# A change to a kernel

A Trainium2 kernel in raw Bass. Each change is traced through the code before it is run; then its result is given, and at the end why.

## The inputs

From the reference program:

~~~python
D_MODEL = 1024
BATCH = 1
SEQ = 1024
DEPTH = 1
DEC_BATCH = 1
DEC_SEQ = 512
PAST_LEN = 128
D_MIX = D_MODEL
D_RWKV = D_MIX // 2
RWKV_HEAD = 64
RWKV_HEADS = D_RWKV // RWKV_HEAD
D_HGRN = D_MIX - D_RWKV
HGRN_HEAD = 128
HGRN_HEADS = D_HGRN // HGRN_HEAD
DECAY_LORA = 64
AAA_LORA = 64
GATE_LORA = 128
HGRN_CHUNK = 32
N_GROUPS = 4
EXPERTS_PER_GROUP = 8
N_EXPERTS = N_GROUPS * EXPERTS_PER_GROUP
TOP_K_IN_GROUP = 2
D_EXPERT = 512
MOE_BLOCK = 128
NORM_EPS = 1e-6
HGRN_NORM_EPS = 1e-5
LNX_EPS = RWKV_HEAD * 1e-5
C_R = 0
C_K = C_R + D_RWKV
C_V = C_K + D_RWKV
C_WD = C_V + D_RWKV
C_AD = C_WD + 2 * DECAY_LORA
C_GD = C_AD + 2 * AAA_LORA
C_RWKV_END = C_GD + GATE_LORA
C_Q = C_RWKV_END
C_F = C_Q + D_HGRN
C_I = C_F + 2 * D_HGRN
C_G = C_I + D_HGRN
D_IN = C_G + D_HGRN
kernel_name = "hymba_rwkv7_hgrn2_hmoe_encoder"
~~~

The reference program's inputs, by name, type and shape:

~~~text
x_prompt: float32 [1, 1024, 1024]
x_sample: float32 [1, 512, 1024]
norm1_w: float32 [1, 1024]
w_in: float32 [1, 1024, 4480]
mu_shift: float32 [1, 1920]
rwkv_w0: float32 [1, 2, 512]
rwkv_w2: float32 [1, 2, 64, 512]
rwkv_a0: float32 [1, 2, 512]
rwkv_a2: float32 [1, 2, 64, 512]
rwkv_g2: float32 [1, 128, 512]
rwkv_k_k: float32 [1, 512]
rwkv_k_a: float32 [1, 512]
rwkv_r_k: float32 [1, 8, 64]
rwkv_lnx_w: float32 [1, 512]
rwkv_lnx_b: float32 [1, 512]
hgrn_lb: float32 [2, 2, 512]
hgrn_gnorm_w: float32 [1, 128]
w_out: float32 [1, 1024, 1024]
norm2_w: float32 [1, 1024]
router_group_w: float32 [1, 1024, 4]
router_group_b: float32 [1, 4]
router_expert_w: float32 [1, 1024, 32]
router_expert_b: float32 [1, 32]
moe_w_gate: float32 [1, 32, 1024, 512]
moe_w_up: float32 [1, 32, 1024, 512]
moe_w_down: float32 [1, 32, 512, 1024]
final_norm_w: float32 [1024]
~~~

## The kernel

This version passes the check below. Parts that the changes do not touch are left out, as marked.

~~~python
from contextlib import ExitStack
import numpy as np
import concourse.bass as bass
from concourse import mybir
F32 = mybir.dt.float32
I32 = mybir.dt.int32
U32 = mybir.dt.uint32
ALU = mybir.AluOpType
ACT = mybir.ActivationFunctionType
AX_X = mybir.AxisListType.X
P = 128
D = 1024
# ... lines 13 to 15 left out
SPAN = 512
SPANS = T // SPAN
TILES = T // P
CH = 32
CHUNKS = T // CH
DR = 512
RH = 64
PAIRS = DR // P
# ... lines 24 to 36 left out
GATED = 2
COLS = [(h, q) for h in range(PAIRS) for q in range(4)] + [(h, 4) for h in range(GATED, PAIRS)]
TILES_P = SEQ_P // P
def mirror(t):
    return TILES_P - 1 - t if t < TILES_P else TILES_P + TILES - 1 - t
FINISHED = [t for c in range(TILES) for t in sorted({c, mirror(c)}) if max(t, mirror(t)) == c]
# ... lines 43 to 48 left out
    last = SEQ_P // CH - 1
    return last - c if c <= last else last + CHUNKS - c
WAY = (slice(None), slice(None, None, -1))
class Marks:
    def __init__(self, sem, names, base=0):
        self.sem, self.names, self.base, self.k = sem, names.split(), base, 0
    def inc(self, name):
        assert self.names[self.k] == name, (self.names[self.k], name)
        self.k = (self.k + 1) % len(self.names)
        return self.sem, 1
    def ago(self, name, step, back):
        return None if isinstance(step, int) and step < back else self.at(name, step - back)
    def at(self, name, step):
        return self.sem, step * len(self.names) + (self.base + self.names.index(name) + 1)
# ... lines 63 to 69 left out
    def full(self, key):
        return (self.made, self.use[key] + 1) if key in self.use else None
    def done(self, key):
        return (self.read, self.use[key] + 1) if key in self.use else None
class Kernel:
    def __init__(self, nc, args, outs, upto):
        self.nc, self.a, self.outs, self.upto = nc, args, outs, upto
        self.ctx = ExitStack()
        self.spent = []
    def sem(self, name):
        handle = self.nc.alloc_semaphore(name)
        self.spent.append(handle)
        return handle
# ... lines 83 to 122 left out
            self.unit = sb("unit", [P, NBLK + 4], I32)
# ... lines 124 to 153 left out
    def scan_tiles(self, sb, stage):
        G, NC = 2 * PAIRS, P // CH
# ... lines 156 to 158 left out
    def first_chunk(self, top):
        G = 2 * PAIRS
# ... lines 161 to 163 left out
    def x1_of(self, t):
        return self.y[:, :, t * P:(t + 1) * P]
# ... lines 166 to 170 left out
    def waits(self, eng, *waits):
        for w in waits:
            if w is not None:
                eng.wait_ge(*w)
# ... lines 175 to 206 left out
    def norm_and_project_rwkv(self):
# ... lines 208 to 210 left out
        at = [s * SPAN if s < SEQ_P // SPAN else s * SPAN + 2 for s in range(SPANS)]
        W = T + 2
        with ExitStack() as ctx:
            sb = lambda n, s, dt=F32: ctx.enter_context(nc.sbuf_tensor(n, s, dt))
            psum = lambda n: ctx.enter_context(nc.psum_tensor(n, [P, SPAN], F32))
# ... lines 216 to 225 left out
            RING, RING_S = 6, 4
# ... lines 227 to 240 left out
            four = ctx.enter_context(nc.psum_tensor("r_four", [P, 4, SPAN], F32))
# ... lines 242 to 245 left out
            ss, rs, nw = sb("n_ss", [P, TILES]), sb("n_rs", [P, TILES]), sb("n_w", [P, KT])
# ... lines 247 to 290 left out
            with nc.Block() as block:
# ... lines 292 to 398 left out
                def _(eng):
# ... lines 400 to 406 left out
                    def proj(g, q, only=range(SPANS)):
                        for s in only:
                            k = place(g, q, s)
                            if g == 0 and q == 0:
                                self.waits(eng, dve_t.at("turned", (s + 1) * SPAN // P - 1))
                            waits = [(w_loaded[q], g * 16 + 16)] if s == 0 else []
                            if k >= 3:
                                waits.append(act_ev.at(f"e{k - 3}", g))
                            elif g:
                                waits.append(act_ev.at(f"e{k + 6}", g - 1))
                            if waits:
                                self.hold_pe(eng, *waits)
                            for c in range(KT):
                                last = nc.tensor.matmul(pp[k % SPANS][:], wcol[q][:, c], self.hT[:, c, s * SPAN:(s + 1) * SPAN],
                                                        start=c == 0, stop=c == KT - 1)
                            last.then_inc(*pe_proj.inc(f"p{k}"))
                    def norm(v):
                        if v < NORMS:
                            self.waits(eng, act_norm.at("sq", v), dve_norm.ago("kk", v, 1))
                            for i in range(SPAN // P):
                                last = nc.tensor.matmul(pn[:, 2 * i:2 * i + 2], ksq[:, i * P:(i + 1) * P],
                                                        self.headsum[:, 0:P:RH], start=True, stop=True)
                            last.then_inc(*pe_norm.inc("ss"))
# ... lines 430 to 482 left out
                    def hgrn(n):
                        self.waits(eng, (self.h_w_loaded[0], 16), act_gate.at("gate", 3 + n))
                        for c in range(KT):
                            last = nc.tensor.matmul(pp[n][:], wcol[2][:, c], self.hT[:, c, n * SPAN:(n + 1) * SPAN],
                                                    start=c == 0, stop=c == KT - 1)
                        last.then_inc(self.h_units, 1)
                    def first():
                        for t in range(4):
                            turn_x(t)
                        for s in range(SPANS):
                            for q in range(3):
                                proj(0, q, (s,))
                                for t in range(2 * place(0, q, s) + 4, min(2 * place(0, q, s) + 6, TILES)):
                                    turn_x(t)
# ... lines 497 to 504 stand in the diff
                        for s in range(SPANS):
# ... lines 506 to 518 left out
                def _(eng):
# ... lines 520 to 532 left out
                    def evac(g, q, only=range(SPANS)):
                        for s in only:
                            k = place(g, q, s)
                            eng.wait_ge(*pe_proj.at(f"p{k}", g))
                            if s == 0 and g:
                                eng.wait_ge(*dve_mix.at(f"mixed{q}", g - 1))
                            nc.scalar.activation(raw[q][:, at[s] + 1:at[s] + 1 + SPAN], pp[k % SPANS][:], ACT.Copy
                                                 ).then_inc(*act_ev.inc(f"e{k}"))
# ... lines 541 to 619 left out
                    evac(1, 0)
                    evac(1, 1)
# ... lines 622 to 629 stand in the diff
                            aux(j, s, 3 * j + s == 0)
# ... lines 631 to 663 left out
                def _(eng):
# ... lines 665 to 712 left out
                    def norm_kk(v):
                        if v < NORMS:
                            j, s = divmod(v, SPANS)
                            self.waits(eng, pe_norm.at("turned", v), pool_aux.at("b1", v - SPANS) if v >= SPANS else None)
                            nc.vector.scalar_tensor_tensor(kk[:, s * SPAN:(s + 1) * SPAN],
                                                           mixed[(j + 1) % 2][0][:, at[s]:at[s] + SPAN], k_k[:, j:j + 1],
                                                           pn[:], ALU.mult, ALU.mult).then_inc(*dve_norm.inc("kk"))
# ... lines 720 to 769 left out
                    mix(1, 0, 1)
# ... lines 771 to 778 stand in the diff
                        for s in range(SPANS):
# ... lines 780 to 784 left out
    def mix_rwkv_project_hgrn(self, spent):
        nc = self.nc
        a_in = self.a
        G = 2 * PAIRS
        M = G // 2
        RING = 4
# ... lines 791 to 797 left out
        with ExitStack() as ctx:
            sb = lambda n, s, dt=F32: ctx.enter_context(nc.sbuf_tensor(n, s, dt))
            psum = lambda n, s: ctx.enter_context(nc.psum_tensor("m_ps_" + n, s, F32))
# ... lines 801 to 859 left out
            kq_stored, v_stored, g_stored, dc_stored = ([self.sem(f"h_{n}_stored{u}") for u in range(2)]
                                                        for n in ("kq", "v", "g", "dc"))
            pe_h = Marks(self.h_units, "unit")
# ... lines 863 to 868 stand in the diff
            dve_q = Marks(self.sem("h_dve_q"), "Q0 K0 Q1 K1 Q2 K2")
            FILLED = 3 + 5 * (P // CH) + 3
# ... lines 871 to 897 left out
            with nc.Block() as block:
# ... lines 899 to 918 left out
                def _(sp):
# ... lines 920 to 941 left out
                    def store_o(c):
                        self.waits(sp, act_c.at("O", c))
                        for d in range(2):
                            chunks = slice(c - 3, c + 1), slice(step_of(c), step_of(c - 3) + 1)
                            by_pos = self.ytok[d].rearrange("(c t) (pos n) -> t pos c n", t=CH, pos=2)[:, :, chunks[d]]
                            for pos in range(2):
                                sp.dma_start(by_pos[:, pos, WAY[d]], oacc[c // 4 % 2][quad[2 * pos + d]].rearrange(
                                    "t c w n -> t c (w n)")).then_inc(out_stored, 16)
# ... lines 950 to 999 left out
# ... lines 1000 to 1012 stand in the diff
                    units = [(d, i, w, c) for d in range(2) for i in range(2) for w in range(2) for c in range(2)]
                    by_turn = [(i, d, w, c) for i in range(2) for d in range(2) for w in range(2) for c in range(2)]
                    def project(it, lo, hi):
                        for p in range(sent(it, lo), sent(it, hi)):
# ... lines 1017 to 1029 left out
                            if c == 3 and COLS[ki][1] == 1:
                                self.waits(eng, act_h.at("unit", place(ki, si)))
                                for i in range(SPAN // P):
                                    last = nc.tensor.transpose(pp[1 - n % 2][:, i * P:(i + 1) * P],
# ... lines 1034 to 1042 stand in the diff
                            r, g = heads[c ^ w], 4 * d + 2 * i + w
                            last = nc.tensor.matmul(ps_s[heads[c], w, 2 * d + i], kb[a % 2][r, g], ar[a % RING][r, g],
                                                    start=True, stop=True)
                        last.then_inc(*pe_s.inc("S"))
                    def power(ps, u, i):
                        for j in range(PAIRS):
                            for q in quad:
# ... lines 1050 to 1054 left out
                                else:
                                    last = nc.tensor.matmul(ps[q, j, CH:2 * CH], pw[u][q, j], px[u][q, j, CH:],
# ... lines 1057 to 1062 stand in the diff
                                           for k in range(2)]:
# ... lines 1064 to 1124 left out
                def _(eng):
                    with nc.allow_non_contiguous_dma(reason="small weights, channel-major"):
                        for i, dst in ((0, lb0), (1, lb1)):
# ... lines 1128 to 1137 stand in the diff
                    def unit(k, s, turned):
                        h, q = COLS[k]
                        self.waits(eng, pe_h.at("unit", place(k, s, turned)))
                        src = pp[(SPANS * k + s) % 2][:]
                        if q == 0:
                            nc.scalar.activation(iraw[s][:], src, ACT.Copy).then_inc(*act_h.inc("unit"))
                        elif turned:
                            self.waits(eng, (v_stored[s % 2], 16 * 5 * (h * (2 - s % 2) + s // 2)))
                            nc.scalar.activation(vst[s % 2][:], src, ACT.Copy).then_inc(*act_h.inc("unit"))
                        elif q == 1:
                            self.waits(eng, dve_q.at(f"Q{s}", 2 * h - 1) if h else None)
                            nc.scalar.activation(qs[:, span(s)], src, ACT.Silu).then_inc(*act_h.inc("unit"))
                        elif q == 4:
                            self.waits(eng, (g_stored[s % 2], 16 * ((h - GATED) * (2 - s % 2) + s // 2)))
                            nc.scalar.activation(gst[s % 2][:], src, ACT.Silu).then_inc(*act_h.inc("unit"))
                        else:
                            m = 2 * h + q - 2
                            self.waits(eng, act_e.at(f"ek{s}", m - 2) if m >= 2 else None)
                            nc.scalar.activation(fl[m % 2][:, span(s)], src, ACT.Sigmoid).then_inc(*act_h.inc("unit"))
# ... lines 1157 to 1163 left out
                    def exps(m, s):
                        d, u = m % 2, (3 * m + s) % 2
                        self.waits(eng, dve_s.at(f"clamp{s}", m), (kq_stored[u], 16 * ((3 * m + s) // 2)))
                        rel = split(fl[m % 2][:, span(s)])
                        nc.scalar.activation(kqst[u][:, 1, WAY[d]], rel, ACT.Exp).then_inc(*act_e.inc(f"eq{s}"))
                        nc.scalar.activation(kqst[u][:, 0, WAY[d]], rel, ACT.Exp, scale=-1.0).then_inc(*act_e.inc(f"ek{s}"))
# ... lines 1170 to 1177 stand in the diff
                            self.waits(eng, pe_c.at("R", c))
                            nc.scalar.activation(rs[:].rearrange("p (i w) v -> p w i v", w=2), ps_ru, ACT.Copy
# ... lines 1180 to 1369 left out
    def routing_tiles(self, sb):
        NT = 2
# ... lines 1372 to 1378 left out
        self.cleared = self.sem("q_cleared")
# ... lines 1380 to 1383 left out
        self.elg, self.rest, self.cand = (sb("q_" + n, [P, NT, EG]) for n in ("elg", "rest", "cand"))
# ... lines 1385 to 1387 left out
        self.before = [sb(f"q_before{u}", [P, NT, NE]) for u in range(2)]
# ... lines 1389 to 1403 left out
        wide = lambda ap, n: ap.unsqueeze(2).broadcast_to((P, NT, n))
# ... lines 1405 to 1478 left out
        v.tensor_scalar(self.inv[:], self.e2[:], 1.0, None, ALU.add).then_inc(*dve.inc("add"))
# ... lines 1480 to 1505 left out
    def mix_hgrn_project_out(self):
        nc = self.nc
        a = self.a
        G = 2 * PAIRS
        NC = P // CH
        KY = 2 * PAIRS
        EPS_R, EPS_H, EPS_2 = RH * 1e-5, 1e-5, 1e-6
        ITEMS = PAIRS * SPANS
        UNITS = ITEMS + TILES
        LAST_PAIR = TILES // 2 - 1
        RING_B, RING_G, RING_X = 2, 2, 3
        EARLY = 6
        with ExitStack() as ctx:
            sb = lambda n, s, dt=F32: ctx.enter_context(nc.sbuf_tensor(n, s, dt))
            psum = lambda n, s: ctx.enter_context(nc.psum_tensor("o_ps_" + n, s, F32))
# ... lines 1521 to 1578 left out
            act_sq = Marks(self.sem("o_act_sq"), "sq")
            act_root = Marks(self.sem("o_act_root"), "root")
            dve_inv = Marks(self.sem("o_dve_inv"), "inv")
            dve_var = Marks(self.sem("o_dve_var"), "sumsq var")
# ... lines 1583 to 1591 stand in the diff
            is_r = lambda k: k < ITEMS
            span = lambda s: slice(s * SPAN, (s + 1) * SPAN)
            tile = lambda t: slice(t * P, (t + 1) * P)
            hgrn = lambda t: y[:, PAIRS:, tile(t)]
            gated_h = lambda n: bank_x.done(("wide", ITEMS + n))
# ... lines 1597 to 1604 left out
            def goes_to(c, d):
                t = mirror(c) if d else c
                return t, t < mirror(t) if d else t > mirror(t)
# ... lines 1608 to 1613 stand in the diff
            FIRST_OUT = [TILES_P, mirror(TILES_P), TILES_P + 1, mirror(TILES_P + 1)]
            def upper(n):
# ... lines 1616 to 1681 stand in the diff
                def run(name, *args):
# ... lines 1683 to 1712 stand in the diff
                    gap(c - 1, budget)
                    run("out", c, 0)
# ... lines 1715 to 1720 left out
                    if c + 2 < TILES:
                        run("prep", c + 2)
# ... lines 1723 to 1728 stand in the diff
            schedule(turn_k=lambda c, d: bank_k.claim(("t", c, d)), grow=lambda c, d: bank_k.claim(("kv", c, d)),
                     out=lambda c, d: bank_o.claim(("o", c, d)),
                     n_wide=lambda k: bank_x.claim(("wide", k)), turn=lambda n, h: bank_x.claim(("turn", n, h)),
                     routed=lambda n: bank_y.claim(("logits", n)),
                     rank=lambda g: bank_y.claim(("rank", g)))
            with nc.Block() as block:
# ... lines 1735 to 1767 left out
                        nc.gpsimd.tensor_tensor(rwkv(n), rwkv(n), by_k(x[:, 0:SPAN]), ALU.add).then_inc(*pool_x.inc("low"))
                        nc.gpsimd.tensor_tensor(upper(n), upper(n), by_k(x[:, SPAN:]), ALU.add).then_inc(*pool_x.inc("high"))
                    schedule(r_sum=r_sum, r_add=r_add, place=lambda g: self.scatter(pool, g))
                @block.sync
                def _(sp):
# ... lines 1773 to 1789 left out
                    def load_g(k):
# ... lines 1791 to 1793 left out
                        if is_r(k):
                            self.waits(sp, dve_r.ago("gated", k, RING_G))
                            for dst, src_of in ((bv, self.bonusv), (gt, self.rgate)):
                                sp.dma_start(by_k(dst[u][:]), src_of[:, :, tile(FINISHED[k])].rearrange("j p t -> p j t")
                                             ).then_inc(g_loaded[u], 16)
# ... lines 1799 to 1804 stand in the diff
                    def load_x(n):
                        if n < TILES:
                            u = n % RING_X
                            if n >= EARLY:
                                self.waits(sp, bank_x.full(("turn", n - RING_X, 1)), (h2_stored[u], n // RING_X * 16))
# ... lines 1810 to 1816 left out
                    def x1(n):
                        t = FINISHED[n]
                        self.waits(sp, dve_x.at("x1", n))
                        for r in (t, TILES) if n == 0 else (t,):
                            sp.dma_start(self.total[r * P:(r + 1) * P].rearrange("p (k n) -> p k n", k=KY), self.x1_of(t)
                                         ).then_inc(total_stored, 16)
# ... lines 1823 to 1878 left out
                def _(eng):
# ... lines 1880 to 1927 left out
                    def r_half(n, h):
                        if n == 0 and h == 1:
                            eng.wait_ge(wout_loaded[0], 16 * PAIRS)
                        self.waits(eng, dve_r.at("gated", n), act_r.ago(f"half{h}", n, 1))
                        for k in range(PAIRS):
                            last = nc.tensor.matmul(ps_out[:, h * SPAN:(h + 1) * SPAN], y[:, k, tile(FINISHED[n])],
                                                    wout[:, k, h * SPAN:(h + 1) * SPAN], start=k == 0, stop=k == PAIRS - 1)
# ... lines 1935 to 1949 stand in the diff
# ... lines 1950 to 1953 left out
                    def routed(n):
# ... lines 1955 to 1965 left out
                def _(eng):
# ... lines 1967 to 1975 left out
                    def n_sq(k):
                        self.waits(eng, dve_var.ago("sumsq", k, 2))
                        if is_r(k):
                            self.waits(eng, pool_sum.at("sum", k))
                            nc.scalar.activation(by_k(sq[k % 2][:]), rwkv(k), ACT.Square).then_inc(*act_sq.inc("sq"))
                        else:
# ... lines 1982 to 1988 stand in the diff
                    def n_wide(k):
                        if is_r(k):
                            self.waits(eng, bank_x.full(("wide", k)), (scales_loaded, 16 * 3))
# ... lines 1992 to 1999 left out
                    def x1(n):
                        self.waits(eng, dve_x.at("x1", n))
                        if n < RING_X:
                            self.waits(eng, pool_x.at("high", n + RING_X))
                        elif n < EARLY:
# ... lines 2005 to 2017 stand in the diff
                    nc.vector.memset(ps_s[:], 0.0).then_inc(cleared, 1)
                    nc.vector.memset(state[1], 0.0).then_inc(cleared, 1)
                    by_chunk = lambda ap: ap.rearrange("p g (n t) -> p g n t", t=CH)
                    def count():
                        self.waits(eng, self.index.at("made", 0))
                        nc.vector.tensor_copy(self.below[:], self.count_i[:]).then_inc(*self.index.inc("count"))
# ... lines 2024 to 2029 left out
# ... lines 2030 to 2045 stand in the diff
                                                decay[:, :, c * NC + 1:c * NC + 2].broadcast_to((P, G, CH)), ALU.mult
                                                ).then_inc(*dve_s.inc("k1"))
                        nc.vector.tensor_tensor(by_chunk(k2(c)), by_chunk(k[:, :, 0:2 * CH]),
                                                to2[:, :, c].unsqueeze(3).broadcast_to((P, G, 2, CH)), ALU.mult
                                                ).then_inc(*dve_s.inc("k2"))
# ... lines 2051 to 2058 stand in the diff
                            eng.wait_ge(filled, FILLED)
                        self.waits(eng, pe_s.at("S", c), bank_o.full(("o", c - 2, 1)))
# ... lines 2061 to 2074 left out
                    def out(c, d):
                        t, second = goes_to(c, d)
                        if second:
                            self.waits(eng, bank_o.full(("o", c, d)), bank_o.done(("o", mirror(c), 1 - d)))
                            nc.vector.tensor_tensor(hgrn(t), hgrn(t), ps_o[:], ALU.add).then_inc(bank_o.read, 1)
# ... lines 2080 to 2086 stand in the diff
                        nc.vector.tensor_scalar(r, r, 1.0 / width, small, ALU.mult, ALU.add).then_inc(*dve_var.inc("var"))
                    def n_inv(k):
# ... lines 2089 to 2107 left out
                        nc.vector.tensor_tensor(rwkv(k), rwkv(k), by_k(gt[u][:]), ALU.mult).then_inc(*dve_r.inc("gated"))
                    def n_wide(k):
                        if not is_r(k):
                            u, rows = k % RING_G, hgrn(FINISHED[k - ITEMS])
                            self.waits(eng, bank_x.full(("wide", k)), (scales_loaded, 16 * 3),
# ... lines 2113 to 2129 stand in the diff
                                                ).then_inc(*dve_t.inc("meansq"))
                    def h2n(n):
# ... lines 2132 to 2140 left out
                    def choose(g, part):
                        if part == 0:
                            self.waits(eng, bank_y.done(("logits", 2 * g + 1)))
# ... lines 2144 to 2151 stand in the diff
        NJ = (T - 1) // P
        with ExitStack() as ctx:
            sb = lambda n, s, dt=F32: ctx.enter_context(nc.sbuf_tensor("q_" + n, s, dt))
            part_i, even_i, limit_i = sb("part_i", [P, 1], I32), sb("even_i", [P, NBLK // 2], I32), sb("limit_i", [P, NJ], I32)
            part, even, limit = sb("part", [P, 1]), sb("even", [P, NBLK // 2]), sb("limit", [P, NJ])
# ... lines 2157 to 2159 left out
            which, begun_at, unit_f, rounds_f = (sb(n, [P, 1]) for n in ("which", "begun_at", "unit_f", "rounds_f"))
            begun = sb("begun", [P, NBLK // 2])
# ... lines 2162 to 2210 left out
                    v.tensor_copy(part[:], part_i[:]).then_inc(*dve.inc("part"))
# ... lines 2212 to 2228 left out
                    v.tensor_reduce(which[:], past[:], AX_X, ALU.add).then_inc(*dve.inc("which"))
# ... lines 2230 to 2236 left out
                    v.tensor_scalar(which[:], which[:], float(NE - 1), None, ALU.min).then_inc(*dve.inc("last"))
# ... lines 2238 to 2243 left out
                    v.tensor_scalar(begun[:], even[:], end[:, NE - 1:NE], None, ALU.is_lt).then_inc(*dve.inc("begun"))
# ... lines 2245 to 2281 left out
    def experts_and_final_norm(self):
        nc = self.nc
        with ExitStack() as ctx:
            sb = lambda n, s, dt=F32: ctx.enter_context(nc.sbuf_tensor("e_" + n, s, dt))
            psum = lambda n, w: ctx.enter_context(nc.psum_tensor("e_ps_" + n, [P, w], F32))
# ... lines 2287 to 2419 left out
                    def late(b, u, half):
                        self.hold_pe(eng, dve.at("hid", b), y_act(b - 1), y_dve(b - 1), (self.wd_loaded[u], half * 16 + 16))
                        for n in range(2):
                            for q in range(KD):
                                last = nc.tensor.matmul(ps_y[:, n * 512:(n + 1) * 512], hid[u][:, q * P:(q + 1) * P],
                                                        wd[u][:, q, n * 512:(n + 1) * 512],
                                                        start=q == 0, stop=q == KD - 1)
                        return last
# ... lines 2428 to 2528 left out
    arrays, args = {}, {}
# ... lines 2530 to 2532 left out
        args[name] = nc.dram_tensor(f"in_{name}_dram", arr.shape, mybir.dt.from_np(arr.dtype),
                                    kind="ExternalInput").ap()
# ... lines 2535 to 2538 left out
~~~

## The check

Each version is built for the chip and then run in the instruction-level simulator with its race detector on. The run must end, and the outputs must be finite and agree with the reference within bounds. A version can fail by a data race, a semaphore race, a deadlock, NaN or inf, wrong values, a read of memory that it has not written, or a refusal by the build. The simulator fills memory that was never written with NaN and refuses most reads of bytes that still belong to an earlier tile. The race detector takes semaphore waits and drains, with what follows from them, as order. Queue order serves between TensorE's matmuls and transposes, except in the row-tile case below; on another engine it does not order a compute instruction's write after an earlier compute instruction's read, whatever the distance. It also counts as data races, when nothing orders them, two engines on one PSUM bank and 32-partition quadrant, reads included; two matmuls from different row tiles of one tiling mode into one bank and quadrant; and two Pool instructions in which different Q7 cores both read or both write the same 16 partitions, the cores being counted from each operand's start partition. A wait on an engine's compute instruction covers its earlier compute instructions. Most reads of SBUF or PSUM bytes last written under another tensor's name are refused, padding included.

## Change 1, to the kernel above

~~~diff
--- before.py
+++ after.py
@@ -497,8 +497,9 @@
                         proj(1, 0)
                         proj(1, 1)
                         norm(0)
-                        proj(1, 2)
+                        proj(1, 2, (0, 1))
                         spread(0)
+                        proj(1, 2, (2,))
                         norm(1)
                     first()
                     for j in range(PAIRS):
@@ -622,8 +623,9 @@
                     norm_sq(0)
                     norm_root(0)
                     norm_wide(0)
-                    evac(1, 2)
+                    evac(1, 2, (0, 1))
                     norm_sq(1)
+                    evac(1, 2, (2,))
                     norm_root(1)
                     for j in range(PAIRS):
                         for s in range(SPANS):
@@ -771,8 +773,8 @@
                     mix(1, 1, 1)
                     norm_max(0)
                     norm_inv(0)
+                    norm_kk(0)
                     mix(1, 2, 1)
-                    norm_kk(0)
                     norm_max(1)
                     norm_inv(1)
                     for j in range(PAIRS):
@@ -863,6 +865,7 @@
             act_h = Marks(self.sem("h_act"), "unit")
             act_ln = Marks(self.sem("h_act_ln"), "ln0 ln1 ln2")
             act_e = Marks(self.sem("h_act_exp"), "eq0 ek0 eq1 ek1 eq2 ek2 dc")
+            self.gates_stored = [(g_stored[u], 16 * (2 - u) * (PAIRS - GATED)) for u in range(2)]
             dve_k = Marks(self.sem("h_dve_k"), "k0 k1 k2")
             dve_s = Marks(self.sem("h_dve_scan"), " ".join(
                 f"scan{s} rel{s} head{s} tail{s} clamp{s}" for s in range(3)) + " join")
@@ -1000,13 +1003,12 @@
                     for i in range(2):
                         sp.dma_start(kq_first[:, i], self.kq.rearrange("d j two p t -> p two (d j) t")[:, i, :, 0:P]
                                      ).then_inc(self.kq_loaded[0], 16)
+                    store_o(CHUNKS - 1)
                     for k, s, turned in done_in(CHUNKS + 1, 0, RATE):
                         store_unit(k, s, turned)
-                    store_o(CHUNKS - 1)
                     sp.wait_ge(out_stored, 16 * 4 * CHUNKS // 4)
                     for u in range(2):
                         sp.wait_ge(v_stored[u], 16 * 5 * (2 - u) * PAIRS)
-                        sp.wait_ge(g_stored[u], 16 * (2 - u) * (PAIRS - GATED))
                 @block.tensor
                 def _(eng):
                     heads = [slice(RH * h, RH * h + RH) for h in range(2)]
@@ -1034,9 +1036,8 @@
                                                                iraw[si][:, i * P:(i + 1) * P], self.ident[:])
                                 last.then_inc(*pe_h.inc("unit"))
                     def scores(a):
-                        if a == 0:
-                            eng.wait_ge(cleared, 1 + 2 * RING)
-                            eng.wait_ge(filled, FILLED)
+                        if a < RING:
+                            eng.wait_ge(cleared, 2 * a + 2)
                         self.waits(eng, (kb_loaded[a % 2], (a // 2 + 1) * 16), (ar_loaded[a % RING], (a // RING + 1) * 16),
                                    dve_a.ago("mask1", a, 1), act_a.ago("T0", a, 1))
                         for d, i, w, c in units:
@@ -1057,6 +1058,8 @@
                                                             start=True, stop=True)
                         return last
                     def right(c):
+                        if c == 0:
+                            eng.wait_ge(filled, FILLED)
                         self.waits(eng, dve_c.ago("state", c, 1), act_c.ago("O", c, 1),
                                    (v_loaded[c % 2], (c // 2 + 1) * V_LOADS), dve_a.at("mask1", c))
                         for i, w, d, k in [(i, w, d, k) for i in range(2) for w in range(2) for d in range(2)
@@ -1128,10 +1131,11 @@
                             for d in range(2):
                                 eng.dma_start(dst[:, d], a_in["hgrn_lb"][d, i].rearrange("(t p) -> p t", p=P)
                                              ).then_inc(params, 16)
+                    for s in range(2):
+                        nc.scalar.activation(iraw[s][:], pp[s][:], ACT.Copy).then_inc(*act_h.inc("unit"))
                     eng.wait_ge(setup, 1)
                     nc.scalar.activation(lb[:], lb0[:], ACT.Sigmoid).then_inc(setup, 1)
                     eng.wait_ge(setup, 4)
-                    eng.wait_ge(cleared, 1 + 2 * RING)
                     def rows(a, w):
                         nc.scalar.activation(kbt[a % RING][:, w::2], ps_s[:, w, :, 2 * CH:], ACT.Copy
                                              ).then_inc(*act_a.inc(f"T{w}"))
@@ -1170,8 +1174,6 @@
                     def decays(m):
                         self.waits(eng, dve_s.at("join", m), (dc_stored[m % 2], 16 * (m // 2)))
                         nc.scalar.activation(dc[m % 2][:], head[m % 2][:], ACT.Exp).then_inc(*act_e.inc("dc"))
-                    for s in range(2):
-                        unit(0, s, False)
                     for c, has_a, has_b, has_c in steps():
                         it, a = c + 2, c + 2
                         if has_c:
@@ -1583,9 +1585,9 @@
             dve_norm = Marks(self.sem("o_dve_norm"), "even odd")
             dve_r = Marks(self.sem("o_dve_rwkv"), "bonus gated")
             dve_wide = Marks(self.sem("o_dve_hgrn_wide"), "wide")
-            pe_out = Marks(self.sem("o_pe_out"), "out")
+            pe_out = Marks(self.sem("o_pe_out"), "low out")
             act_t = Marks(self.sem("o_act_t"), "sq root")
-            dve_x = Marks(self.sem("o_dve_x1"), "x1")
+            dve_x = Marks(self.sem("o_dve_x1"), "low x1")
             dve_t = Marks(self.sem("o_dve_t"), "meansq inv h2")
             bank_k, bank_o, bank_x, bank_y = (Bank(self.sem(f"o_{n}_made"), self.sem(f"o_{n}_read")) for n in "koxy")
             FILLED = 1 + 2 * NC + 2 * (NC - 1)
@@ -1608,6 +1610,10 @@
             def chunk(n, d):
                 first = (NC - 1 - n if d else n) * CH
                 return slice(first, first + CH)
+            def spread_of(k):
+                if k < 0:
+                    return None
+                return dve_norm.at("odd", k) if is_r(k) else dve_wide.at("wide", k - ITEMS)
             def summed(t):
                 c = max(t, mirror(t))
                 return bank_o.done(("o", c, int(t != c)))
@@ -1616,66 +1622,67 @@
                 return hgrn(FIRST_OUT[n]) if n < 4 else by_k(spare[n - 4][:])
             def fillers():
                 out = []
+                ready = lambda n: max(FINISHED[n], mirror(FINISHED[n]))
+                def r(name, k, cost=0.0, *more):
+                    if 0 <= k < (EARLY if name in ("r_half", "r_evict", "r_add", "r_load") else ITEMS):
+                        out.append((name, (k,) + more, cost, -1))
+                def h(name, n, cost=0.0, *more):
+                    if 0 <= n < TILES:
+                        k = ITEMS + n if name in ("n_sq", "n_ss", "n_root", "n_inv", "n_wide") else n
+                        out.append((name, (k,) + more, cost, ready(n)))
+                def route(name, n, lag, *more):
+                    g = (n - lag) // 2 - 1
+                    if (n - lag) % 2 == 0 and 0 <= g < LAST_PAIR:
+                        out.append((name, (g,) + more, 0.4 if name == "rank" else 0, ready(2 * g + 1)))
                 for i in range(ITEMS + 5):
-                    if 0 <= i - 6 < EARLY:
-                        out.append(("r_evict", (i - 6, 0), 0, -1))
-                    if 0 <= i - 7 < EARLY:
-                        out.append(("r_add", (i - 7,), 0, -1))
-                    if 0 <= i - 8 < EARLY:
-                        out.append(("r_load", (i - 8,), 0, -1))
-                    if 0 <= i - 5 < EARLY:
-                        out.append(("r_half", (i - 5, 1), 3.5, -1))
-                    for name, k, cost in (("r_sum", i + 1, 0), ("n_inv", i - 2, 0), ("r_next", i, 1.0), ("n_sq", i, 0),
-                                          ("n_ss", i - 1, 0.9), ("n_wide", i - 3, 1.1), ("r_gate", i - 4, 0)):
-                        if 0 <= k < ITEMS:
-                            out.append((name, (k,), cost, -1))
-                    if 0 <= i - 5 < EARLY:
-                        out.append(("r_evict", (i - 5, 1), 0, -1))
-                        out.append(("r_half", (i - 5, 0), 3.5, -1))
-                ready = lambda n: max(FINISHED[n], mirror(FINISHED[n])) if n < TILES else 0
-                def norm(name, n, cost=0.0):
-                    if n < TILES:
-                        out.append((name, (ITEMS + n,), cost, ready(n)))
-                def late(name, n, cost, *more):
-                    if 0 <= n < TILES:
-                        out.append((name, (n,) + more, cost, 0))
-                def route(name, n, *more):
-                    g = (n - 1) // 2 - 1
-                    if n % 2 and 0 <= g < LAST_PAIR:
-                        out.append((name, (g,) + more, 0.4 if name == "rank" else 0, 0))
-                norm("n_sq", 0)
-                norm("n_ss", 0)
-                norm("n_inv", 0)
-                norm("n_wide", 0, 1.1)
-                for n in range(TILES + 1):
-                    norm("n_sq", n + 1)
-                    late("h2n", n - 1, 0)
-                    if n >= EARLY:
-                        late("half", n, 3.5, 0, 0)
-                    norm("n_ss", n + 1)
-                    route("choose", n, 0)
-                    late("turn", n - 1, 1.1, 0)
-                    if n == TILES:
-                        route("place", n - 1)
-                    norm("n_inv", n + 1)
-                    late("half", n, 3.5, 0, 1)
-                    norm("n_wide", n + 1, 1.1)
-                    route("choose", n, 1)
-                    if n >= EARLY:
-                        late("half", n, 3.5, 1, 0)
-                    route("choose", n, 2)
-                    if n < TILES - 1:
-                        route("weigh", n)
-                    late("turn", n - 1, 1.1, 1)
-                    late("half", n, 3.5, 1, 1)
-                    late("x1", n, 0)
-                    late("routed", n - 1, 1.7)
-                    route("rank", n)
-                    late("msq", n, 0)
-                    if n < TILES - 1:
-                        route("place", n)
+                    m = (i - 5) // 2 if i % 2 else -1
+                    r("r_sum", i + 1)
+                    r("n_sq", i)
+                    r("n_ss", i - 1)
+                    r("n_wide", i - 3, 1.1)
+                    r("n_root", i - 1)
+                    r("r_half", m, 3.5, 1)
+                    r("n_inv", i - 2)
+                    r("r_next", i, 1.0)
+                    r("r_gate", i - 4)
+                    r("r_evict", m, 0, 1)
+                    r("r_half", m, 3.5, 0)
+                    r("r_evict", m, 0, 0)
+                    r("r_add", m)
+                    r("r_load", m)
+                for n in range(-2, TILES + 3):
+                    whole = n >= EARLY
+                    h("n_inv", n + 1)
+                    h("turn", n - 2, 1.1, 0)
+                    route("rank", n, 3)
+                    if whole:
+                        h("half", n, 3.5, 0, 0)
+                    h("msq", n - 1)
+                    h("m_root", n - 1)
+                    h("n_sq", n + 2)
+                    route("choose", n, 2, 1)
+                    if whole:
+                        h("half", n, 3.5, 1, 0)
                     else:
-                        route("weigh", n)
+                        h("half", n, 3.5, 0, 1)
+                    h("turn", n - 2, 1.1, 1)
+                    h("h2n", n - 1)
+                    route("place", n, 3)
+                    if not whole:
+                        h("x1_half", n, 0, 0)
+                    h("n_ss", n + 2, 9.0 if n in (-1, TILES_P - 1) else 0)
+                    if whole:
+                        h("half", n, 3.5, 0, 1)
+                        h("x1_half", n, 0, 0)
+                    h("n_wide", n + 1, 1.1)
+                    h("n_root", n + 2)
+                    route("choose", n, 2, 2)
+                    route("weigh", n, 2)
+                    h("half", n, 3.5, 1, 1)
+                    h("x1_half", n, 0, 1)
+                    h("x1", n)
+                    h("routed", n - 2, 1.7)
+                    route("choose", n, 1, 0)
                 return out
             def schedule(**do):
                 rest = fillers()
@@ -1683,30 +1690,31 @@
                     if name in do:
                         do[name](*args)
                 def gap(c, budget):
-                    while rest and budget > 0 and rest[0][3] <= c:
-                        name, args, cost, _ = rest.pop(0)
+                    while budget > 0:
+                        at = next((i for i, item in enumerate(rest) if item[3] <= max(c, TILES_P - 1)), None)
+                        if at is None or rest[at][3] > c:
+                            break
+                        name, args, cost, _ = rest.pop(at)
                         run(name, *args)
                         budget -= cost
                 run("r_sum", 0)
-                run("prep", 0)
+                run("prep_q", 0)
+                run("turn_k", 0, 0)
                 run("scores", 0)
-                gap(-1, 1.0)
-                run("turn_k", 0, 0)
+                run("grow", 0, 0)
+                run("turn_k", 0, 1)
+                run("grow", 0, 1)
                 run("prep", 1)
                 gap(-1, 1.0)
-                run("grow", 0, 0)
-                gap(-1, 1.0)
-                run("turn_k", 0, 1)
-                gap(-1, 1.0)
-                run("grow", 0, 1)
+                run("prep_q", 1)
                 run("count")
                 for c in range(TILES):
                     more = c + 1 < TILES
                     if TILES_P <= c < TILES_P + 2:
-                        while ("x1", (2 * (c - TILES_P) + 1,), 0, 0) in rest:
-                            name, args, _, _ = rest.pop(0)
-                            run(name, *args)
-                    budget = 2.0 if c < TILES_P // 2 + 1 else 6.0
+                        n = 2 * (c - TILES_P) + 1
+                        while any(item[0] == "x1" and item[1][0] <= n for item in rest):
+                            gap(c - 1, 0.01)
+                    budget = 1.0 if c < TILES_P // 2 + 1 else 2.0
                     if more:
                         run("scores", c + 1)
                         run("turn_k", c + 1, 0)
@@ -1723,6 +1731,8 @@
                     gap(c - 1, budget)
                     if more:
                         run("grow", c + 1, 1)
+                    if c + 2 < TILES:
+                        run("prep_q", c + 2)
                     gap(c, budget)
                 run("scanned")
                 gap(TILES, 1e9)
@@ -1799,6 +1809,8 @@
                         else:
                             t = FINISHED[k - ITEMS]
                             back = k - RING_G
+                            if k == ITEMS:
+                                self.waits(sp, *self.gates_stored)
                             self.waits(sp, dve_r.at("gated", back) if is_r(back) else gated_h(back - ITEMS))
                             sp.dma_start(by_k(gt[u][:]), self.hgate[:, :, tile(t)].rearrange("j p t -> p j t")
                                          ).then_inc(g_loaded[u], 16)
@@ -1935,15 +1947,17 @@
                         last.then_inc(*pe_r.inc(f"half{h}"))
                     def half(n, h, part):
                         begun = PAIRS if n < EARLY else 0
-                        if h == 0 and part == (n < EARLY):
-                            if n == 0:
+                        if part == (n < EARLY):
+                            if n == 0 and h == 0:
                                 self.waits(eng, (wout_loaded[1], 16 * PAIRS), act_r.at("half0", EARLY - 1))
-                            self.waits(eng, dve_r.at("gated", n), gated_h(n), dve_x.ago("x1", n, 1))
+                            self.waits(eng, dve_r.at("gated", n), dve_x.ago("x1" if h else "low", n, 1))
+                        if part:
+                            self.waits(eng, gated_h(n))
                         for k in range(part * PAIRS, (part + 1) * PAIRS):
                             last = nc.tensor.matmul(ps_out[:, h * SPAN:(h + 1) * SPAN], y[:, k, tile(FINISHED[n])],
                                                     wout[:, k, h * SPAN:(h + 1) * SPAN], start=k == begun, stop=k == KY - 1)
-                        if h and part:
-                            last.then_inc(*pe_out.inc("out"))
+                        if part:
+                            last.then_inc(*pe_out.inc("out" if h else "low"))
                     def turn(n, h):
                         self.waits(eng, dve_t.at("h2", n), bank_x.free(("turn", n, h)))
                         for i in range(PAIRS):
@@ -1982,7 +1996,7 @@
                             t = FINISHED[k - ITEMS]
                             self.waits(eng, summed(t))
                             nc.scalar.activation(by_k(sq[k % 2][:]), hgrn(t), ACT.Square).then_inc(*act_sq.inc("sq"))
-                    def n_ss(k):
+                    def n_root(k):
                         r = var[k % 2][:, 0:2 * PAIRS if is_r(k) else PAIRS]
                         self.waits(eng, dve_var.at("var", k))
                         nc.scalar.activation(r, r, ACT.Sqrt).then_inc(*act_root.inc("root"))
@@ -2005,13 +2019,13 @@
                             self.waits(eng, bank_x.full(("turn", n - RING_X, 1)), (h2_stored[n % RING_X], n // RING_X * 16))
                         nc.scalar.activation(by_k(work[n % RING_X][:]), self.x1_of(FINISHED[n]), ACT.Square,
                                              accum_out=ss[:, n:n + 1]).then_inc(*act_t.inc("sq"))
-                    def msq(n):
+                    def m_root(n):
                         self.waits(eng, dve_t.at("meansq", n))
                         nc.scalar.activation(rq[:, n:n + 1], rq[:, n:n + 1], ACT.Sqrt).then_inc(*act_t.inc("root"))
                     def turn(n, h):
                         self.waits(eng, bank_x.full(("turn", n, h)), bank_y.full(("logits", n - 1)))
                         nc.scalar.activation(h2T[:, h * SPAN:(h + 1) * SPAN], ps_x[:], ACT.Copy).then_inc(bank_x.read, 1)
-                    schedule(turn_k=turn_k, out=out, n_sq=n_sq, n_ss=n_ss, n_wide=n_wide, r_evict=r_evict, x1=x1, msq=msq, turn=turn,
+                    schedule(turn_k=turn_k, out=out, n_sq=n_sq, n_root=n_root, n_wide=n_wide, r_evict=r_evict, x1=x1, m_root=m_root, turn=turn,
                              weigh=lambda g: self.weigh(eng, g))
                 @block.vector
                 def _(eng):
@@ -2030,16 +2044,6 @@
                         nc.vector.memset(self.before[0][:, 0], 0.0).then_inc(*self.index.inc("none"))
                     def prep(c):
                         u = c % 2
-                        def scale_q():
-                            for d in range(2):
-                                g = by_dir(d)
-                                last = nc.vector.tensor_tensor(
-                                    by_chunk(qs[u][:, g])[:, :, WAY[d]], by_chunk(kq(c)[:, 1][:, g]),
-                                    upto[:, g, c].unsqueeze(3).broadcast_to((P, PAIRS, NC, CH)), ALU.mult)
-                            last.then_inc(*dve_s.inc("q"))
-                        if c == 0:
-                            scale_q()
-                            return
                         self.waits(eng, (kq_loaded[u], (c // 2 + 1) * 32), bank_k.full(("t", c - 2, 1)))
                         k = kq(c)[:, 0]
                         nc.vector.tensor_tensor(k1[u][:], k[:, :, 0:CH],
@@ -2051,8 +2055,15 @@
                         nc.vector.tensor_tensor(by_chunk(k3(c)), by_chunk(k),
                                                 to3[:, :, c].unsqueeze(3).broadcast_to((P, G, NC, CH)), ALU.mult
                                                 ).then_inc(*dve_s.inc("k3"))
-                        self.waits(eng, bank_o.full(("o", c - 2, 1)))
-                        scale_q()
+                    def prep_q(c):
+                        u = c % 2
+                        self.waits(eng, (kq_loaded[u], (c // 2 + 1) * 32) if c else None, bank_o.full(("o", c - 2, 1)))
+                        for d in range(2):
+                            g = by_dir(d)
+                            last = nc.vector.tensor_tensor(
+                                by_chunk(qs[u][:, g])[:, :, WAY[d]], by_chunk(kq(c)[:, 1][:, g]),
+                                upto[:, g, c].unsqueeze(3).broadcast_to((P, PAIRS, NC, CH)), ALU.mult)
+                        last.then_inc(*dve_s.inc("q"))
                     def scores(c):
                         u = c % 2
                         if c == 0:
@@ -2080,7 +2091,7 @@
                     def n_ss(k):
                         width, small = (RH, EPS_R) if is_r(k) else (P, EPS_H)
                         r = var[k % 2][:, 0:SPAN // width]
-                        self.waits(eng, act_sq.at("sq", k))
+                        self.waits(eng, act_sq.at("sq", k), spread_of(k - 2))
                         nc.vector.tensor_reduce(r, sq[k % 2][:].rearrange("p (h n) -> p h n", n=width), AX_X, ALU.add
                                                 ).then_inc(*dve_var.inc("sumsq"))
                         self.waits(eng, dve_var.at("sumsq", k))
@@ -2113,17 +2124,17 @@
                                        (g_loaded[u], 32 * ITEMS // RING_G + 16 * ((k - ITEMS) // RING_G + 1)))
                             nc.vector.scalar_tensor_tensor(rows, by_k(ps_x[:]), gn[:], by_k(gt[u][:]), ALU.mult, ALU.mult
                                                            ).then_inc(bank_x.read, 1)
-                    def x1(n):
-                        u = n % RING_X
+                    def x1_half(n, h):
+                        u, t = n % RING_X, FINISHED[n]
                         if n < EARLY:
-                            self.waits(eng, pe_out.at("out", n), pool_x.at("high", n))
-                            nc.vector.tensor_tensor(rwkv(n), by_k(ps_out[:, 0:SPAN]), rwkv(n), ALU.add)
-                            nc.vector.tensor_tensor(hgrn(FINISHED[n]), by_k(ps_out[:, SPAN:]), upper(n), ALU.add
-                                                    ).then_inc(*dve_x.inc("x1"))
-                            return
-                        self.waits(eng, pe_out.at("out", n), (x_loaded[u], (n // RING_X + 1) * 16))
-                        nc.vector.tensor_tensor(self.x1_of(FINISHED[n]), by_k(ps_out[:]), by_k(work[u][:]), ALU.add
-                                                ).then_inc(*dve_x.inc("x1"))
+                            begun = (rwkv(n), upper(n))
+                            self.waits(eng, pool_x.at("high", n))
+                        else:
+                            begun = (by_k(work[u][:, 0:SPAN]), by_k(work[u][:, SPAN:]))
+                            self.waits(eng, (x_loaded[u], (n // RING_X + 1) * 16))
+                        self.waits(eng, pe_out.at("out" if h else "low", n))
+                        nc.vector.tensor_tensor(hgrn(t) if h else rwkv(n), by_k(ps_out[:, h * SPAN:(h + 1) * SPAN]), begun[h],
+                                                ALU.add).then_inc(*dve_x.inc("x1" if h else "low"))
                     def msq(n):
                         self.waits(eng, act_t.at("sq", n))
                         nc.vector.tensor_scalar(rq[:, n:n + 1], ss[:, n:n + 1], 1.0 / D, EPS_2, ALU.mult, ALU.add
@@ -2144,8 +2155,8 @@
                         self.choose(eng, g, part)
                     def place(g):
                         self.place(eng, g, ps_y, bank_y.full(("rank", g)), (bank_y.read, 1), bank_y.done(("rank", g)))
-                    schedule(prep=prep, count=count, scores=scores, grow=grow, out=out, n_ss=n_ss, n_inv=n_inv,
-                             n_wide=n_wide, r_gate=r_gate, x1=x1, msq=msq, h2n=h2n, routed=routed, choose=choose, place=place)
+                    schedule(prep=prep, prep_q=prep_q, count=count, scores=scores, grow=grow, out=out, n_ss=n_ss, n_inv=n_inv,
+                             n_wide=n_wide, r_gate=r_gate, x1_half=x1_half, msq=msq, h2n=h2n, routed=routed, choose=choose, place=place)
     def route(self):
         nc = self.nc
         G = TILES // 2 - 1
~~~

### Trace

**Step 1. Hunks in order.**
1. PE first stage: `proj(1, 2)` becomes spans (0, 1), then `spread(0)`, then span 2. Touches `pp`, `pn`.
2. ACT: `evac(1, 2)` is split the same way around `norm_sq(1)`.
3. DVE: `norm_kk(0)` moves ahead of `mix(1, 2, 1)`.
4. New `self.gates_stored`: pairs of `g_stored[u]` and a total.
5. SP tail: `store_o(CHUNKS - 1)` goes first; the closing `g_stored` waits go.
6. PE `scores`: `cleared` becomes `2 * a + 2` for a < RING; the `filled` wait leaves.
7. `right(0)` gains the `filled` wait.
8. ACT: copies of `pp[0]`, `pp[1]` into `iraw` open the block without a `pe_h` wait; its `cleared` wait goes.
9. The old `unit(0, s, False)` calls go.
10. Output stage: `pe_out` is "low out", `dve_x` is "low x1"; `spread_of` is new.
11. `fillers`, `gap` and the opening are rewritten.
12. `prep_q` is run per chunk.
13. SP waits `gates_stored` at k == ITEMS.
14. `half` waits per half; ACT `n_ss` becomes `n_root`, `msq` becomes `m_root`.
15. DVE: `prep` and `x1` are split; `n_ss` gains a wait.

**Step 2. Hunks 1 to 3: a cycle?** PE `spread(0)` precedes span 2. Taking `place(1, 2, s)` as 6, 7, 8, the projections wait e3, e4, e5 at g = 1. ACT issues `evac(1, 1)` before `norm_sq(0)`, so these come first. DVE runs `norm_inv(0)`, then `norm_kk(0)`, which waits `pe_norm.at("turned", 0)`. PE reaches that after spans 0 and 1 and needs nothing from `mix(1, 2, 1)`. `norm(1)` waits `sq` 1 and `kk` 0, both issued without it. ACT's `evac(1, 2, (2,))` waits p8, which PE issues before `norm(1)`. No loop appears on the printed lines. The bodies of `spread` and `norm_sq` are left out.

**Step 3. Hunk 8: does the copy read finished data?** `pe_h = Marks(self.h_units, "unit")` shares its semaphore with `hgrn(n)` of the first stage: `last.then_inc(self.h_units, 1)` on `pp[n]`. Units 0 and 1 are therefore projected in the earlier block. The copies lie at the head of a new block, and the tensors of each stage are freed and reallocated across that boundary, so the code relies on the block end to order engines. With that order PE's results are complete. The `act_h` increments remain first and second, so `place` values hold, and `COLS[0]` is (0, 0), the `iraw` case. The bytes and the name are those that `unit` read before.

**Step 4. Hunks 6 and 7: `cleared`.** The old total is 1 + 2·RING = 9. The new waits are 2, 4, 6, 8. This suits two clears per ring slot in slot order, the odd one last. The instructions that raise `cleared` are left out, so this order cannot be read here. If the odd clear is the state's, `right(0)` still waits `dve_a.at("mask1", 0)`, which covers earlier DVE work if DVE issues it. ACT's `rows` read `ps_s` after PE scores, so the clear is inherited through PE. `filled` remains before `right(0)`; whether the power steps read those fills is not shown.

**Step 5. Hunks 4, 5, 13: gate stores.** Totals: u = 0 gives 16·2·2 = 64, u = 1 gives 32. ACT's slot waits reach 48 and 16, so of the waits on `g_stored` only the moved one covers the last store of each slot. For DRAM, `load_g(12)` is the first reader of `self.hgate` and the later ones follow it on SP. The Trainium skill says a DMA has landed only at its full increment, and that wait holds.
What of `gst` in SBUF? The last store may still read it after the block. A next-stage tensor at those bytes, written before `load_g(12)` with nothing to order that write after the store, would race. The allocations of `gst` and of the output stage's tensors are left out, so the overlap is open. This stays the main doubt.

**Step 6. Filler order.** With T = 1536, `FINISHED` is [3,4,2,5,1,6,0,7,9,10,8,11] and ready is 4,4,5,5,6,6,7,7,10,10,11,11. `gap` may skip items of ready 10 or 11, which are n ≥ 8. Items of one name stand in rising n, so each name's order survives. All engines walk the same list.
Trip n = -2: `n_sq`, `n_ss`, `n_root` of 0. Trip -1: `n_inv(0)`, the same trio for 1, `n_wide(0)`. Trip 0: `half(0, 0, 1)` finds `gated_h(0)` issued. Trip 6: `turn(4)`, the `half` parts, `x1_half(6)`. Trip 13: `turn(11)` and `routed(11)`.
Marks: `sq`(n) in trip n, `root`(n) in n+1, then `sq`(n+1); `meansq`, `inv`, `h2` are likewise cyclic. `choose` 0 of g = 0 falls in n = 3 after `routed(1)`; parts 1 and 2 and `weigh` in n = 4; `rank` and `place` in n = 5, before `choose` 0 of g = 1.
For c = 8 the loop drains to x1(1), for c = 9 to x1(3), so `upper` at tiles 8, 11, 9, 10 is read before the scan outputs are issued. The loop cannot spin, because those items have ready ≤ 7.

**Step 7. `x1_half` overwriting operands.** For n ≥ 6, h = 0 writes `rwkv(n)`, which `half(n, 1, 0)` reads. List order is `half` (0,0), (1,0), (0,1), and only (0,1) increments "low". The Trainium skill says matmuls complete in program order, so "low" covers (1,0). Then `half(n, 1, 1)` reads only k 4 to 7, which are written after "out". For n < 6 only part 1 runs and reads only k 4 to 7.
`ps_out` halves are 512 fp32 each, one bank apiece. The next `half` 0 waits "low" of n-1 and `half` 1 waits "x1" of n-1. The first h = 1 start relies on `r_evict` (m,1) preceding (m,0), covered by `half0`.

**Step 8. `prep_q`, `n_ss`.** DVE order remains q0, scores 0, k's 1, q1, scores 1, so the cyclic `dve_s` names fit. `prep_q(c)` waits the load and `("o", c - 2, 1)`. `n_ss(k)` waits `spread_of(k - 2)`: n_ss(14) at n = 0 needs `wide` 0, where n_inv(12) ran at n = -1. The chain is satisfied. Each operand is PSUM or SBUF on DVE with at most one PSUM tensor.

**Step 9. Work ring.** x1(n), h2n(n-1) and turn(n-2) use three different slots of RING_X = 3. `load_x(n)` waits turn(n-3, 1), issued in trip n-1, ahead of x1_half(n). SP's call site is left out.

**Step 10. Weighing.** No printed line yields a cycle, a mark assertion or an uncovered overwrite in the new order. The riskiest access is `x1_half(n, 0)` on `rwkv(n)`, closed by `if part: last.then_inc(*pe_out.inc("out" if h else "low"))` with the list order. The strongest remaining risk is a data race on `gst`, then the `cleared` counts, both on unseen lines. The forecast is a pass, with a data race as the likeliest failure.

Verdict before the run: it passes the check (chance of passing: 63 in 100).

### Result

The version passed the check. It also gave the right result on a Trainium2 chip.

## Why change 1 passed

A near version failed with a data race:

~~~text
RaceCondition: Single-core race (core 0)
WRITE(y) without proper synchronization with prior op READ(y) which is PE instruction #11679, but this WRITE is only synchronized with PE instructions through #11674.
Prior Instruction I-19785 :  PE Matmult wait:S[o_dve_x1]>=12 out=[dt.float32@o_ps_out_set+512:[[1024, 128], [1, 512]]] in=[dt.float32@o_wout_set+512:[[8192, 128], [1, 512]], dt.float32@y_set:[[12288, 128], [1, 128]]] start_tensor_calc=True stop_tensor_calc=False tile_size=(128, 128) tile_position=(0, 0) 
[cut]
~~~

From that version to this one:

~~~diff
--- before.py
+++ after.py
@@ -1652,8 +1652,9 @@
                     r("r_load", m)
                 for n in range(-2, TILES + 3):
+                    whole = n >= EARLY
                     h("n_inv", n + 1)
                     h("turn", n - 2, 1.1, 0)
                     route("rank", n, 3)
-                    if n >= EARLY:
+                    if whole:
                         h("half", n, 3.5, 0, 0)
                     h("msq", n - 1)
@@ -1661,12 +1662,17 @@
                     h("n_sq", n + 2)
                     route("choose", n, 2, 1)
-                    h("half", n, 3.5, 0, 1)
+                    if whole:
+                        h("half", n, 3.5, 1, 0)
+                    else:
+                        h("half", n, 3.5, 0, 1)
                     h("turn", n - 2, 1.1, 1)
                     h("h2n", n - 1)
                     route("place", n, 3)
-                    h("x1_half", n, 0, 0)
+                    if not whole:
+                        h("x1_half", n, 0, 0)
                     h("n_ss", n + 2, 9.0 if n in (-1, TILES_P - 1) else 0)
-                    if n >= EARLY:
-                        h("half", n, 3.5, 1, 0)
+                    if whole:
+                        h("half", n, 3.5, 0, 1)
+                        h("x1_half", n, 0, 0)
                     h("n_wide", n + 1, 1.1)
                     h("n_root", n + 2)
~~~

The place most likely to break is `x1_half(n, 0)` for n >= EARLY. It writes `rwkv(n)`, the k 0 to 3 part of `y`, in place, while `half(n, 1, 0)` reads those bytes for the other output half. Of the counts that PE raises, the DVE there waits only for "low", which `half(n, 0, 1)` increments.

Here `fillers` issues `half` (0,0), (1,0), then (0,1), and only then `x1_half(n, 0)`. The Trainium skill states that matmuls complete in program order, so "low" also covers the (1,0) readers. `half(n, 1, 1)` reads k 4 to 7, which only `x1_half(n, 1)` overwrites, after "out".

The near version put (1,0) after `x1_half(n, 0)`. Its message names the reader. Offset 512 in `o_ps_out` and `o_wout` means h = 1, and `start_tensor_calc=True` means k = 0. The wait `o_dve_x1` >= 12 is `at("x1", 5)` = 5·2 + 2, so n = 6; FINISHED[6] = 0 fits the zero offset in `y`. The writer is cut, but is likely `x1_half(6, 0)`. #11674 is likely the last matmul of `half(6, 0, 1)`: the four transposes of `turn(4, 1)` fit between it and #11679.

For n < EARLY only part 1 runs, so the old position is safe.

The trace in hindsight. Step 7 decided it: only (0,1) increments "low" in both versions, and the list order that the step reads is what separates this version from the near one. One sentence of step 8 is too broad: `prep_q(0)` waits no load, since the wait is `None` for c = 0, as `prep(0)` waited none before. Recounted: `cleared` 2, 4, 6, 8 against 9; gate totals 64 and 32 with last slot waits 48 and 16; the FINISHED list; `n_ss(14)` waiting `wide` 0.

Step 2 assumed the values of `place`. Step 3 rested on order at the block boundary, step 4 on the unseen clears and step 5 on unseen allocations. The clean check shows no race on `gst` and no bad `cleared` count in the simulator; the correct chip run agrees but does not prove the absence of a race.

To carry over. When an in-place update is split into halves released by separate semaphore counts, list every matmul that reads the overwritten operand, including those for the other output half, and check that each is issued no later than the matmul that increments the awaited count.
